# New hand-placed instruction orders for the first pairs of the up projection on the tensor, scalar, vector and sync engines

A Trainium2 kernel in raw Bass, reviewed for correctness before it was run.

## The reference

~~~python
import jax, jax.numpy as jnp
from jax import lax
import numpy as np
import math
D_MODEL = 1024
BATCH = 1
SEQ = 1024
DEPTH = 1
D_MIX = D_MODEL
D_POOL = D_MIX // 2
POOL_WINDOWS = (2, 4, 8, 16)
N_POOL_GROUPS = len(POOL_WINDOWS)
POOL_GROUP = D_POOL // N_POOL_GROUPS
HEAD_DIM = 64
D_ATTN = D_MIX - D_POOL
N_HEADS = D_ATTN // HEAD_DIM
N_KV_HEADS = 2
GQA_GROUP = N_HEADS // N_KV_HEADS
D_KV = N_KV_HEADS * HEAD_DIM
WINDOW = 128
BLOCK = 128
IN_WIDTHS = (D_POOL, D_POOL, D_ATTN, D_KV, D_KV, D_ATTN)
D_IN = sum(IN_WIDTHS)
EPS = 1e-6
NEG_INF = -1e30
def rmsnorm(x, gain):
    x32 = x.astype(jnp.float32)
    y = x32 * lax.rsqrt(jnp.mean(x32 * x32, axis=-1, keepdims=True) + EPS) * gain.astype(jnp.float32)
    return y.astype(x.dtype)
def alibi_slopes():
    return jnp.exp2(-8.0 * jnp.arange(1, N_HEADS + 1, dtype=jnp.float32) / N_HEADS)
def pool_mixer(u, w_grp, scale):
    B, S, _ = u.shape
    u32 = u.astype(jnp.float32).reshape(B, S, N_POOL_GROUPS, POOL_GROUP)
    csum = jnp.cumsum(u32, axis=1)
    csum = jnp.concatenate([jnp.zeros_like(csum[:, :1]), csum], axis=1)
    pos = jnp.arange(1, S + 1, dtype=jnp.float32)
    means = []
    for g, w in enumerate(POOL_WINDOWS):
        c = csum[:, :, g]
        lo = jnp.concatenate([jnp.zeros_like(c[:, :w - 1]), c[:, :S + 1 - w]], axis=1)
        count = jnp.minimum(pos, float(w))[None, :, None]
        means.append((c[:, 1:] - lo) / count)
    pooled = jnp.stack(means, axis=2) - u32
    mixed = jnp.einsum('bsgc,gcd->bsgd', pooled.astype(u.dtype), w_grp)
    return mixed.reshape(B, S, D_POOL) * scale
def swa_sink_attention(q, k, v, sinks):
    B, S, _ = q.shape
    NB = S // BLOCK
    q = q.reshape(B, NB, BLOCK, N_KV_HEADS, GQA_GROUP, HEAD_DIM)
    k = k.reshape(B, NB, BLOCK, N_KV_HEADS, HEAD_DIM)
    v = v.reshape(B, NB, BLOCK, N_KV_HEADS, HEAD_DIM)
    def with_prev(t):
        prev = jnp.concatenate([jnp.zeros_like(t[:, :1]), t[:, :-1]], axis=1)
        return jnp.concatenate([prev, t], axis=2)
    kb, vb = with_prev(k), with_prev(v)
    scores = jnp.einsum('bnqhgd,bnkhd->bnhgqk', q, kb).astype(jnp.float32) * (HEAD_DIM ** -0.5)
    qi = jnp.arange(BLOCK)[:, None]
    kj = jnp.arange(2 * BLOCK)[None, :]
    dist = qi + BLOCK - kj
    in_win = (dist >= 0) & (dist < WINDOW)
    key_exists = (jnp.arange(NB)[:, None, None] > 0) | (kj >= BLOCK)[None]
    valid = in_win[None] & key_exists
    slopes = alibi_slopes().reshape(N_KV_HEADS, GQA_GROUP)
    bias = -slopes[:, :, None, None] * dist.astype(jnp.float32)
    scores = jnp.where(valid[None, :, None, None], scores + bias, NEG_INF)
    sink = jnp.broadcast_to(sinks.astype(jnp.float32).reshape(N_KV_HEADS, GQA_GROUP, 1, 1),
                            scores.shape[:-1] + (1,))
    probs = jax.nn.softmax(jnp.concatenate([scores, sink], axis=-1), axis=-1)[..., :-1]
    out = jnp.einsum('bnhgqk,bnkhd->bnqhgd', probs.astype(v.dtype), vb)
    return out.reshape(B, S, D_ATTN)
def first_inputs(seed: int = 0) -> dict:
    key = jax.random.key(seed)
    ks = jax.random.split(key, 9)
    x = jax.random.normal(ks[0], (BATCH, SEQ, D_MODEL), jnp.float32)
    w_in = jax.random.normal(ks[1], (DEPTH, D_MODEL, D_IN), jnp.float32) * D_MODEL ** -0.5
    pool_w = jax.random.normal(ks[2], (DEPTH, N_POOL_GROUPS, POOL_GROUP, POOL_GROUP), jnp.float32) * POOL_GROUP ** -0.5
    pool_scale = 1.0 + 0.1 * jax.random.normal(ks[3], (DEPTH, D_POOL), jnp.float32)
    attn_sinks = 0.5 * jax.random.normal(ks[4], (DEPTH, N_HEADS), jnp.float32)
    w_out = jax.random.normal(ks[5], (DEPTH, D_MIX, D_MODEL), jnp.float32) * D_MIX ** -0.5
    norm_pre = 1.0 + 0.1 * jax.random.normal(ks[6], (DEPTH, D_MODEL), jnp.float32)
    norm_post = 1.0 + 0.1 * jax.random.normal(ks[7], (DEPTH, D_MODEL), jnp.float32)
    return {"x": x, "w_in": w_in, "pool_w": pool_w, "pool_scale": pool_scale,
            "attn_sinks": attn_sinks, "w_out": w_out, "norm_pre": norm_pre, "norm_post": norm_post}
def first_block(x, w_in, pool_w, pool_scale, attn_sinks, w_out, norm_pre, norm_post):
    splits = [int(s) for s in np.cumsum(IN_WIDTHS)[:-1]]
    for layer in range(DEPTH):
        h = rmsnorm(x, norm_pre[layer])
        proj = h @ w_in[layer]
        pool_u, pool_gate, q, k, v, attn_gate = jnp.split(proj, splits, axis=-1)
        pool_out = pool_mixer(pool_u, pool_w[layer], pool_scale[layer]) * jax.nn.silu(pool_gate)
        attn_out = swa_sink_attention(q, k, v, attn_sinks[layer]) * jax.nn.silu(attn_gate)
        y = jnp.concatenate([pool_out, attn_out], axis=-1) @ w_out[layer]
        x = x + rmsnorm(y, norm_post[layer])
    return x
CHUNK = 64
Q_BLOCK = 128
H_FOX = 8
H_CHK = 8
W_FOX = H_FOX * HEAD_DIM
W_CHK = H_CHK * HEAD_DIM
LEFT_CHUNKS = 8
MAX_REL = 128
N_REL = 2 * MAX_REL + 1
N_BRANCH = 2
D_FF = 4 * D_MODEL
NEG = -1e30
N_IN = 3 * W_FOX + H_FOX + 3 * W_CHK + N_BRANCH * D_MODEL
SPLITS = tuple(np.cumsum([W_FOX, W_FOX, W_FOX, H_FOX, W_CHK, W_CHK, W_CHK]).tolist())
def rms_norm(x, g):
    xf = x.astype(jnp.float32)
    y = xf * lax.rsqrt(jnp.mean(xf * xf, axis=-1, keepdims=True) + EPS)
    return (y * g.astype(jnp.float32)).astype(x.dtype)
def to_heads(t, h):
    b, s, _ = t.shape
    return t.reshape(b, s, h, HEAD_DIM).transpose(0, 2, 1, 3)
def from_heads(t):
    b, h, s, d = t.shape
    return t.transpose(0, 2, 1, 3).reshape(b, s, h * d)
def forgetting_attention(q, k, v, log_f):
    b, h, s, d = q.shape
    nblk = s // Q_BLOCK
    scale = 1.0 / math.sqrt(d)
    c = jnp.cumsum(log_f, axis=-1)
    qb = q.reshape(b, h, nblk, Q_BLOCK, d).transpose(2, 0, 1, 3, 4)
    cb = c.reshape(b, h, nblk, Q_BLOCK).transpose(2, 0, 1, 3)
    key_pos = jnp.arange(s, dtype=jnp.int32)
    def block(args):
        qi, ci, i = args
        sc = jnp.einsum('bhqd,bhkd->bhqk', qi, k, preferred_element_type=jnp.float32)
        sc = sc * scale + ci[..., None] - c[:, :, None, :]
        tq = i * Q_BLOCK + jnp.arange(Q_BLOCK, dtype=jnp.int32)
        mask = key_pos[None, :] <= tq[:, None]
        sc = jnp.where(mask, sc, NEG)
        p = jax.nn.softmax(sc, axis=-1).astype(v.dtype)
        return jnp.einsum('bhqk,bhkd->bhqd', p, v)
    out = lax.map(block, (qb, cb, jnp.arange(nblk, dtype=jnp.int32)))
    return out.transpose(1, 2, 0, 3, 4).reshape(b, h, s, d)
def chunk_band_attention(q, k, v, rel_bias):
    b, h, s, d = q.shape
    nblk = s // Q_BLOCK
    scale = 1.0 / math.sqrt(d)
    pad = LEFT_CHUNKS * CHUNK
    band = pad + Q_BLOCK
    kp = jnp.pad(k, ((0, 0), (0, 0), (pad, 0), (0, 0)))
    vp = jnp.pad(v, ((0, 0), (0, 0), (pad, 0), (0, 0)))
    qb = q.reshape(b, h, nblk, Q_BLOCK, d).transpose(2, 0, 1, 3, 4)
    def block(args):
        qi, i = args
        p0 = i * Q_BLOCK
        kb = lax.dynamic_slice_in_dim(kp, p0, band, axis=2)
        vb = lax.dynamic_slice_in_dim(vp, p0, band, axis=2)
        tq = p0 + jnp.arange(Q_BLOCK, dtype=jnp.int32)
        sk = p0 - pad + jnp.arange(band, dtype=jnp.int32)
        cq = tq // CHUNK
        ck = sk // CHUNK
        valid = (sk[None, :] >= 0) & (ck[None, :] <= cq[:, None]) & (ck[None, :] >= cq[:, None] - LEFT_CHUNKS)
        rel = jnp.clip(tq[:, None] - sk[None, :], -MAX_REL, MAX_REL) + MAX_REL
        bias = rel_bias[:, rel].astype(jnp.float32)
        sc = jnp.einsum('bhqd,bhkd->bhqk', qi, kb, preferred_element_type=jnp.float32)
        sc = jnp.where(valid, sc * scale + bias[None], NEG)
        p = jax.nn.softmax(sc, axis=-1).astype(vb.dtype)
        return jnp.einsum('bhqk,bhkd->bhqd', p, vb)
    out = lax.map(block, (qb, jnp.arange(nblk, dtype=jnp.int32)))
    return out.transpose(1, 2, 0, 3, 4).reshape(b, h, s, d)
def second_inputs(seed: int = 0) -> dict:
    key = jax.random.key(seed)
    ks = jax.random.split(key, 14)
    nrm = lambda k, shape, fan_in: jax.random.normal(k, shape, jnp.float32) * (fan_in ** -0.5)
    x = jax.random.normal(ks[0], (BATCH, SEQ, D_MODEL), jnp.float32)
    norm1 = 1.0 + 0.02 * jax.random.normal(ks[1], (DEPTH, D_MODEL), jnp.float32)
    w_in = nrm(ks[2], (DEPTH, D_MODEL, N_IN), D_MODEL)
    forget_bias = jnp.linspace(1.0, 6.0, H_FOX, dtype=jnp.float32)[None, :] + 0.1 * jax.random.normal(ks[3], (DEPTH, H_FOX), jnp.float32)
    rel_bias = 0.5 * jax.random.normal(ks[4], (DEPTH, H_CHK, N_REL), jnp.float32)
    w_branch_a = nrm(ks[5], (DEPTH, W_FOX, D_MODEL), W_FOX)
    w_branch_b = nrm(ks[6], (DEPTH, W_CHK, D_MODEL), W_CHK)
    w_out = nrm(ks[7], (DEPTH, D_MODEL, D_MODEL), D_MODEL)
    norm2 = 1.0 + 0.02 * jax.random.normal(ks[8], (DEPTH, D_MODEL), jnp.float32)
    w_up = nrm(ks[9], (DEPTH, D_MODEL, D_FF), D_MODEL)
    w_down = nrm(ks[10], (DEPTH, D_FF, D_MODEL), D_FF)
    final_norm = 1.0 + 0.02 * jax.random.normal(ks[11], (D_MODEL,), jnp.float32)
    return {"x": x, "norm1": norm1, "w_in": w_in, "forget_bias": forget_bias,
            "rel_bias": rel_bias, "w_branch_a": w_branch_a, "w_branch_b": w_branch_b,
            "w_out": w_out, "norm2": norm2, "w_up": w_up, "w_down": w_down,
            "final_norm": final_norm}
def second_block(x, norm1, w_in, forget_bias, rel_bias, w_branch_a, w_branch_b,
              w_out, norm2, w_up, w_down, final_norm):
    for l in range(DEPTH):
        h = rms_norm(x, norm1[l])
        proj = h @ w_in[l]
        qa, ka, va, fa, qc, kc, vc, gates = jnp.split(proj, SPLITS, axis=-1)
        log_f = jax.nn.log_sigmoid((fa + forget_bias[l]).astype(jnp.float32))
        log_f = log_f.transpose(0, 2, 1)
        o_a = from_heads(forgetting_attention(to_heads(qa, H_FOX), to_heads(ka, H_FOX),
                                              to_heads(va, H_FOX), log_f))
        o_b = from_heads(chunk_band_attention(to_heads(qc, H_CHK), to_heads(kc, H_CHK),
                                              to_heads(vc, H_CHK), rel_bias[l]))
        g_a, g_b = jnp.split(jax.nn.sigmoid(gates), N_BRANCH, axis=-1)
        merged = g_a * (o_a @ w_branch_a[l]) + g_b * (o_b @ w_branch_b[l])
        x = x + merged @ w_out[l]
        h2 = rms_norm(x, norm2[l])
        x = x + jnp.square(jax.nn.relu(h2 @ w_up[l])) @ w_down[l]
    return rms_norm(x, final_norm)
def setup_inputs(seed=0):
    out = dict(first_inputs(seed))
    for name, value in second_inputs(seed + 1).items():
        if name != "x":
            out[name + "_2"] = value
    return out
def reference(
    x, w_in, pool_w, pool_scale, attn_sinks, w_out, norm_pre, norm_post, norm1_2, w_in_2,
    forget_bias_2, rel_bias_2, w_branch_a_2, w_branch_b_2, w_out_2, norm2_2, w_up_2, w_down_2,
    final_norm_2,
):
    x = first_block(
        x, w_in, pool_w, pool_scale, attn_sinks, w_out, norm_pre, norm_post,
    )
    return second_block(
        x, norm1_2, w_in_2, forget_bias_2, rel_bias_2, w_branch_a_2, w_branch_b_2, w_out_2,
        norm2_2, w_up_2, w_down_2, final_norm_2,
    )
_drawn_inputs = setup_inputs
def setup_inputs(seed=0):
    import zlib
    import numpy as np
    out = dict(_drawn_inputs(seed))
    spreads = {}
    factors = {'attn_sinks': 5.432,
     'norm1_2': 8.0,
     'rel_bias_2': 3.264,
     'norm2_2': 3.597,
     'final_norm_2': 2.673}
    for name, (base, spread) in spreads.items():
        noise = np.random.default_rng([zlib.crc32(name.encode()), seed]).standard_normal(out[name].shape)
        drawn = base * np.exp(spread * noise) if base else spread * noise
        out[name] = __import__('jax').numpy.asarray(drawn.astype(out[name].dtype))
    for name, factor in factors.items():
        out[name] = (out[name] * factor).astype(out[name].dtype)
    return out
~~~

## The kernel before

This version passed the check below.

Parts that the change does not touch are left out, as marked.

~~~python
from contextlib import ExitStack
import concourse.bass as bass
from concourse import mybir
F32 = mybir.dt.float32
F32R = mybir.dt.float32r
BF16 = mybir.dt.bfloat16
ALU = mybir.AluOpType
FN = mybir.ActivationFunctionType
AX = mybir.AxisListType
P = 128
S = 1024
D = 1024
NT = S // P
KT = D // P
EPS = 1e-6
NEG = -1e30
LOWEST = -3.0e38
POOL_ORDER = (3, 2, 1, 0)
POOL_SLOT = (0, 1, 3, 2)
STEP_ORDER = (3, 0, 2, 1)
SLAB_OF_MERGED = (3, 1, 2, 4, 5, 6, 7, 0)
FILL = (0.3, 0.3, 0.4)
HALVES = ((0, 0), (1, 0), (0, 1))
# ... lines 24 to 196 left out
class Memory:
    def __init__(self, nc, ctx, ins, out, scratch):
# ... lines 199 to 203 left out
        self.u_d = nc.dram_tensor("scratch_u", (4, 7, P, 4, 512), F32, kind="Internal").ap()
        def sb(name, shape, dt):
            return ctx.enter_context(nc.sbuf_tensor(name, shape, dt))
        def both(name, words):
            with nc.sbuf_tensor(name + "f", [P, words], F32) as f:
# ... lines 209 to 224 left out
        self.banks = [ctx.enter_context(nc.psum_tensor(f"b{i}", [P, 512], F32))[:] for i in range(8)]
# ... lines 226 to 228 left out
        def sem(name):
            return Sem(name, ctx.enter_context(nc.semaphore(name)))
# ... lines 231 to 250 left out
        XF, YF, WF, XR, YR, WR = self.XF, self.YF, self.WF, self.XR, self.YR, self.WR
# ... lines 252 to 296 left out
        low, high = [XR[:, i * 8192:i * 8192 + 8192].rearrange("p (k l t) -> p k l t", k=4, l=2) for i in range(2)]
        self.B11, self.T1 = low[:, :, :, 0:512], low[:, :, :, 512:1024]
        self.B21, self.B22 = high[:, :, :, 0:512], high[:, :, :, 512:1024]
        self.T2, self.T3, self.T4 = quarters(YR[:, 8192:12288]), quarters(WR[:, 0:4096]), quarters(YR[:, 0:4096])
        plain = XF[:, 0:8192].rearrange("p (k l t) -> p k l t", k=4, l=2)
        self.plain = {"B11": plain[:, :, :, 0:512], "T1": plain[:, :, :, 512:1024], "T2": quarters(YF[:, 8192:12288]),
                      "T3": quarters(WF[:, 0:4096]), "T4": quarters(YF[:, 0:4096])}
        self.slots = [self.stage[:, i, :] for i in range(3)] + [YF[:, 14336:15360]]
        self.sums = YF[:, 4096:6144]
# ... lines 306 to 314 left out
        self.sf = [self.stage[:, 0:2, :].rearrange("p a (k t) -> p (a k) t", k=2), four(WF[:, 8192:10240])]
        self.room_s, self.room_t = [self.T1, self.B22], [self.B21, self.T2]
        self.half0 = [self.plain["B11"], quarters(YF[:, 12288:16384])]
        self.half1 = quarters(self.ring_f[:, 0:4096])
# ... lines 319 to 413 left out
FIRST_STEPS, FIRST_QUOTA, SWA_QUOTA, SWA_TAIL = 10, 7, 4.5, 2
LEAD, ATT_QUOTA, LAST_QUOTA, ATT_TAIL, FIXED_KEYS = 6, 48, 37, 3, 2
DENSE_BANKS = (0, 1, 2, 3, 4, 7)
TURN_BANKS, SCORE_BANKS, OUT_BANKS = (5, 6), (2, 3), (4, 7)
ATT_TURN_BANKS, ATT_OUT_BANK = (5, 6, 7), 4
NATURAL_BANKS = ((0, 1), (2, 3), (4, 7))
# ... lines 420 to 424 left out
def tensor_program(pe, m, at, note, units, swa, att):
# ... lines 426 to 436 left out
    def turn_rows(stage, t, h, banks):
        for part in range(2):
# ... lines 439 to 447 left out
            if stage == "f" and t > 3:
                freed[b] = ("B22 low", t) if part else ("T1 first", t)
            else:
                freed[b] = ("ht", stage, t, part)
# ... lines 452 to 638 left out
    def natural(stage, names, acts, ready, turned):
        def part(t, n):
# ... lines 641 to 654 left out
            if n == KT - 1:
                freed[b0] = freed[b1] = ("post", stage, t)
                note.bank["nat", stage, t] = (b0, b1)
            if t == NT - 1:
# ... lines 659 to 845 left out
    for kind, i in up_order("PE"):
        p, q, r = P_BANKS[i % 3], Q_BANKS[i % 2], R_BANKS[i % 2]
        if kind == "tile" and i == 7:
            turn_rows("f", 7, m.ht3[1], TURN_BANKS)
        elif kind == "P1":
            pe.wait_ge(*at["low", "a", i])
            pe.wait_ge(*at["ht", "f", 3, 1])
            pe.wait_ge(*at[freed[p]])
            seventh("P1", i, m.room_a[i % 2], 0, m.B11, p, True)
        elif kind == "P2":
            pe.wait_ge(*at[freed[q]])
            seventh("P2", i, m.room_a[i % 2], 4, m.B21, q, True)
            freed[q] = ("C11", i)
        elif kind == "P5":
            pe.wait_ge(*at["low", "s12", i])
            pe.wait_ge(*at["T1 low", 7])
            pe.wait_ge(*at[freed[r]])
            seventh("P5", i, m.room_s12[i % 2], 0, m.T1, r, True)
        elif kind == "P6":
            pe.wait_ge(*at["T2 low", 7])
            pe.wait_ge(*at["r1", i])
            seventh("P6", i, m.room_s12[i % 2], 4, m.T2, p, False)
        elif kind == "P3":
            pe.wait_ge(*at["low", "s43", i])
            pe.wait_ge(*at["B22 low", 7])
            pe.wait_ge(*at["z5", i])
            seventh("P3", i, m.room_s43, 0, m.B22, r, False)
            freed[r] = ("C12", i)
        elif kind == "P7":
            pe.wait_ge(*at["T3 low", 7])
            pe.wait_ge(*at["u2", i])
            seventh("P7", i, m.room_s43, 4, m.T3, p, False)
        elif kind == "P4":
            pe.wait_ge(*at["low", "a22", i])
            for t in range(4, NT):
                pe.wait_ge(*at["T4 low", t])
            pe.wait_ge(*at["C22", i])
            seventh("P4", i, m.room_a22[i % 2], 0, m.T4, p, False)
            freed[p] = ("C21", i)
    for n in range(28):
        kind = DOWN_ORDER[n % 7]
        pe.wait_ge(*at["low S", n])
        pe.wait_ge(*at["low T", n])
        for t in range(4):
            b = (DOWN_BANKS if kind in ("P1", "P6", "P7", "P4") else OTHER_DOWN_BANKS)[t]
            pe.wait_ge(*at[freed[b]])
            for k in range(4):
                for i, (ls, lt) in enumerate(((0, 0), (0, 1), (1, 0))):
                    own, other = m.room_s[n % 2][:, k, ls, block(t)], m.room_t[n % 2][:, k, lt, :]
                    if kind in ("P1", "P2", "P5"):
                        sent = pe.matmul(m.banks[b], own, other, k == 0 and i == 0, k == 3 and i == 2)
                    else:
                        sent = pe.matmul_onto(m.banks[b], own, other, k == 3 and i == 2)
            sent.then_inc(m.p_dense, ("back", n, t))
            note.bank["back", n, t] = b
            freed[b] = ("added", n, t)
def up_order(engine):
    tensor = [("P1", 0), ("P2", 0), ("P1", 1), ("tile", 7), ("P2", 1), ("P5", 0), ("P6", 0), ("P3", 0), ("P7", 0),
            ("P5", 1), ("P6", 1), ("P3", 1), ("P1", 2), ("P7", 1), ("P5", 2), ("P2", 2), ("P6", 2), ("P3", 2),
            ("P4", 0), ("P4", 1)]
    scalar = [("post", 7), ("P1", 0), ("s12", 0), ("B22", 7), ("T1", 7), ("T2", 7), ("P1", 1), ("C11", 0), ("T3", 7),
            ("s43", 0), ("P5", 0), ("a22", 0), ("P6", 0), ("s12", 1), ("C12", 0), ("P5", 1), ("s43", 1), ("P7", 0),
            ("a", 2), ("P6", 1), ("C11", 1), ("a22", 1), ("C12", 1), ("s12", 2), ("P1", 2), ("T4", 4), ("P5", 2),
            ("P7", 1), ("T4", 5), ("s43", 2), ("T4", 6), ("P6", 2), ("T4", 7), ("a", 3), ("s12", 3), ("P4", 0),
            ("C12", 2), ("C11", 2), ("P4", 1), ("a22", 2)]
    vector = [("post", 7), ("T1", 6), ("T2", 6), ("mean", 7), ("T3", 6), ("row", 7), ("s12f", 0), ("C11", 0),
            ("tile T1", 7), ("tile T2", 7), ("T1", 7), ("s12", 0), ("tile T3 first", 7), ("T2", 7), ("tile B22", 7),
            ("s43f", 0), ("tile T3", 7), ("T3", 7), ("s43", 0), ("a22", 0), ("s12f", 1), ("s12", 1), ("C12", 0),
            ("s43f", 1), ("P7", 0), ("s43", 1), ("a", 2), ("US", 0), ("C11", 1), ("a22", 1), ("s12f", 2), ("C12", 1),
            ("s12", 2), ("T4f", 4), ("P7", 1), ("T4", 4), ("T4f", 5), ("s43f", 2), ("T4", 5), ("T4f", 6), ("s43", 2),
            ("T4", 6), ("T4f", 7), ("a", 3), ("s12f", 3), ("s12", 3), ("T4", 7), ("U4", 0), ("US", 1), ("C12", 2),
            ("C11", 2), ("U4", 1), ("a22", 2)]
    sync = [("post", 7), ("C11", 0), ("a22", 0), ("US", 0), ("C11", 1), ("a22", 1), ("U4", 0), ("US", 1), ("C11", 2),
            ("U4", 1), ("a22", 2)]
    out = {"PE": tensor, "ACT": scalar, "DVE": vector, "SP": sync}[engine][:]
    for i in range(3, PAIRS):
        out += [("P1", i), ("P7", i - 1), ("P5", i), ("s43f", i), ("US", i - 1), ("P2", i), ("C11", i), ("s43", i),
                ("P4", i - 1), ("U4", i - 1)]
        if i < PAIRS - 1:
            out += [("a", i + 1), ("P6", i), ("s12f", i + 1), ("P3", i), ("C12", i), ("s12", i + 1), ("a22", i)]
        else:
            out += [("prepS", 0), ("P6", i), ("a22", i), ("P3", i), ("C12", i), ("P7", i), ("prepT", 0), ("US", i),
                    ("P4", i), ("U4", i)]
    return out
PAIRS = 16
DOWN_ORDER = ("P1", "P5", "P6", "P3", "P7", "P2", "P4")
STORED = ("A11", "A12", "A22", "S1", "S2", "S3", "S4")
SHARE_OF = {"P1": "A11", "P2": "A12", "P3": "S4", "P4": "A22", "P5": "S1", "P6": "S2", "P7": "S3"}
P_BANKS, Q_BANKS, R_BANKS = (0, 4, 5), (1, 7), (2, 3)
DOWN_BANKS, OTHER_DOWN_BANKS = (6, 4, 5, 1), (7, 2, 3, 0)
def last_group(n):
    return 1
def scalar_program(act, m, at, note, units, swa, att):
    def split_high(place):
        for u in note.prepared.get(place, ()):
            room = note.room[u.name]
            hi, _ = parts_of(u, room)
            act.wait_ge(*at["staged", u.name])
            for key in note.room_free[u.name]:
                act.wait_ge(*at[key])
            act.activation(hi, staged(m, u), FN.Copy).then_inc(m.a_w, ("high", u.name))
    def turned_high(stage, t, dst, parts=(0, 1)):
        for part in parts:
            b = note.bank["turned", stage, t, part]
            view = dst[:, part * 8192:(part + 1) * 8192].rearrange("p (k l t) -> p k l t", k=4, l=2)
            act.wait_ge(*at["turned", stage, t, part])
            act.activation(view[:, :, 0, block(t)], m.banks[b].rearrange("p (k t) -> p k t", k=4), FN.Copy).then_inc(
                m.a_hi, ("ht high", stage, t, part))
    def evac_k(name, dst, h, room_free):
        b = note.bank[name, h]
        act.wait_ge(*at["dense", name, h])
        act.wait_ge(*at[room_free])
        for j in range(2):
            rows = slice(64 * j, 64 * j + 64)
            sent = act.activation(dst[rows, j, 0, half(h)], m.banks[b][rows, :], FN.Copy)
        sent.then_inc(m.a_ev, ("k high", name, h))
    def evac_q(name, dst, h, room_free):
        b = note.bank[name, h]
        act.wait_ge(*at["dense", name, h])
# ... lines 965 to 986 left out
    def square(stage, t, h, r, free):
        slot = {"in": 0, "c": 2, "f": 3}[stage]
        act.wait_ge(*at[("post", "out2", t) if stage == "f" else ("x row", stage, t)])
        act.wait_ge(*at[free])
        act.activation(h, r, FN.Square, acc=m.ssq[:, slot, t, 0:1]).then_inc(m.a_ev, ("square", stage, t))
# ... lines 992 to 1048 left out
    def evac_u(n, g, h):
        act.wait_ge(*at["dense", f"u{g}", h])
        act.wait_ge(*at["top", "swa", 15 if n == 0 else 31])
        act.wait_ge(*at["pool mean", n - 2] if n > 1 else (None, 0))
        act.activation(m.U[n % 2][:, half(h)], m.banks[note.bank[f"u{g}", h]], FN.Copy).then_inc(
            m.a_ev, ("free", f"u{g}", h))
# ... lines 1055 to 1088 left out
    def pooled_high(n):
        g = POOL_ORDER[n]
        act.wait_ge(*at["pool mean", n])
        act.wait_ge(*at["mix", n - 1, 1] if n else (None, 0))
        act.activation(m.pooled[:, 0, :], m.SS[(g + 1) % 2], FN.Copy).then_inc(m.a_hi, ("pooled high", n))
# ... lines 1094 to 1113 left out
    def post_y(t):
# ... lines 1115 to 1119 left out
        else:
            act.wait_ge(*at["mlow", 3, 1])
            act.wait_ge(*at["pool mean", 3])
            act.wait_ge(*at["dense", "pg0", 1])
        for j, b in enumerate((b0, b1)):
# ... lines 1125 to 1315 left out
    def tile_high(t):
        b = note.bank["turned", "f", t, 1]
        act.wait_ge(*at["turned", "f", t, 1])
        act.activation(m.B22[:, :, 0, block(t - 4)], m.banks[b].rearrange("p (k t) -> p k t", k=4), FN.Copy).then_inc(
            m.a_hi, ("B22 high", t))
    def sum_high(name, room, t):
        act.wait_ge(*at[f"{name} full", t])
# ... lines 1323 to 1335 left out
    def weights_high(part, i):
        slot_a, slot_b = m.slots[2 * i % 4], m.slots[(2 * i + 1) % 4]
        if part == "a":
            room, src = m.room_a[i % 2][:, 0:1024], slot_a
            free = ("P2", i - 2) if i > 1 else ("nat", "out2", 7, 0) if i else ("dense", "br7a", 1)
            act.wait_ge(*at["up loaded", i, 0])
            act.wait_ge(*at["merged sum", 7, 1])
        elif part == "s12":
            room, src = m.room_s12[i % 2][:, 0:1024], m.sums[:, 0:1024]
            free = ("P6", i - 2) if i > 1 else ("nat", "out2", 7, 2)
            act.wait_ge(*at["s12 sums", i])
        elif part == "s43":
            room, src, free = m.room_s43[:, 0:1024], m.sums[:, 1024:2048], ("P7", i - 1) if i else ("nat", "out2", 7, 7)
            act.wait_ge(*at["s43 sums", i])
        else:
            room, src, free = m.room_a22[i % 2][:, 0:512], slot_b[:, 512:1024], ("P4", i - 2) if i > 1 else ("h", "f", 7)
            act.wait_ge(*at["nat", "out2", 7, 7])
            act.wait_ge(*at["up loaded", i, 1])
# ... lines 1354 to 1361 left out
    def prep_high(n, which):
        c, kind = n // 7, DOWN_ORDER[n % 7]
        act.wait_ge(*at[("back", n - 2, 3) if n > 1 else (("P3" if which == "S" else "P6") if n else
                                                          ("P5" if which == "S" else "P2"), PAIRS - 1)])
        if which == "S":
            act.wait_ge(*at["share loaded", n])
# ... lines 1368 to 1372 left out
    for t in (4, 5, 6):
        if t == 6:
            weights_high("a", 1)
        tile_high(t)
        sum_high("T1", m.T1, t)
        sum_high("T2", m.T2, t)
        sum_high("T3", m.T3, t)
        if t < 6:
            square_f(t + 1, ("turned", "f", t - 1, 1))
    for kind, i in up_order("ACT"):
        p, r = P_BANKS[i % 3], R_BANKS[i % 2]
        if kind == "post":
            square_f(7, ("turned", "f", 5, 1))
        elif kind == "B22":
            tile_high(i)
        elif kind in ("T1", "T2", "T3", "T4"):
            sum_high(kind, {"T1": m.T1, "T2": m.T2, "T3": m.T3, "T4": m.T4}[kind], i)
        elif kind == "P1":
            act.wait_ge(*at["P1", i])
            act.wait_ge(*at[("C11", i - 1) if i else ("x2 stored", 6)])
            act.activation(m.r1, m.banks[p], FN.Copy).then_inc(m.a_ev, ("r1", i))
        elif kind == "C11":
            relu_square("A11", i, m.ua11, m.ua11, ("C11", i), None)
        elif kind == "P5":
            act.wait_ge(*at["P5", i])
            act.wait_ge(*at[("C22", i - 1) if i else ("x2 stored", 5)])
            act.activation(m.z5, m.banks[r], FN.Copy).then_inc(m.a_ev, ("z5", i))
        elif kind == "P6":
            act.wait_ge(*at["P6", i])
            act.wait_ge(*at["C12", i - 1] if i else at["x2 stored", 6])
            act.activation(m.u2, m.banks[p], FN.Copy).then_inc(m.a_ev, ("u2", i))
        elif kind == "C12":
            relu_square("A21", i, m.ua21, m.ua21, ("C12", i), None)
        elif kind == "P7":
            relu_square("A22", i, m.ua22, m.ua22, ("C22", i), None)
        elif kind == "P4":
            relu_square("A12", i, m.ua12, m.banks[p], ("P4", i), ("kept", "A12", i - 1) if i else ("turned", "f", 7, 1))
        elif kind in ("a", "s12", "s43", "a22"):
            weights_high(kind, i)
        elif kind == "prepS":
            prep_high(0, "S")
        elif kind == "prepT":
            prep_high(0, "T")
    first = {"P1": m.c11, "P5": m.c22, "P6": m.c12, "P4": m.c21}
    def last_square(t, half):
        cs = slice(half * 512, half * 512 + 512)
# ... lines 1419 to 1423 left out
    for n in range(28):
# ... lines 1425 to 1428 left out
        for t in range(4):
            if c == 0 and kind in first:
                act.wait_ge(*at["back", n, t])
                if t == 0:
                    act.wait_ge(*at["P4", PAIRS - 1])
                    for name in STORED:
                        act.wait_ge(*at["kept", name, PAIRS - 1])
                act.activation(first[kind][:, t, :], m.banks[note.bank["back", n, t]], FN.Copy).then_inc(
                    m.a_ev, ("added", n, t))
            elif c == 3 and kind in ("P3", "P7", "P2", "P4"):
                act.wait_ge(*at["added", n, t])
                last_square(t if kind in ("P3", "P2") else 4 + t, int(kind in ("P3", "P7")))
def back_source(m, c, kind):
    return {"P1": m.half0[c % 2][:, :, 0, :], "P2": m.half1[:, :, 0, :], "P3": m.half1[:, :, 1, :], "P5": m.t12,
            "P6": m.t12, "P7": m.half0[c % 2][:, :, 1, :], "P4": m.half1[:, :, 0, :]}[kind]
def back_ready(c, kind):
    return {"P1": ("B11 of", c), "P2": ("B21 of", c), "P3": ("B22 of", c), "P5": ("T1 of", c), "P6": ("T2 of", c),
            "P7": ("T3 of", c), "P4": ("T4 of", c)}[kind]
def score_room(m, s):
    step = s.step
# ... lines 1449 to 1451 left out
def vector_program(dve, m, at, note, units, swa, att):
# ... lines 1453 to 1467 left out
    def mean_square(stage, slot, t, parts=1):
        s = m.ssq[:, slot, t, :]
        dve.wait_ge(*at["square", stage, t])
        if parts == 2:
            dve.tensor_tensor(s[:, 0:1], s[:, 0:1], s[:, 1:2], ALU.add).then_inc(m.v_sm, ("square sum", stage, t))
            dve.wait_ge(*at["square sum", stage, t])
        dve.tensor_scalar(s[:, 2:3], s[:, 0:1], 1.0 / D, ALU.mult, EPS, ALU.add).then_inc(m.v_sm, ("mean square", stage, t))
    def k_low(name, dst, h, room_free):
        b = note.bank[name, h]
# ... lines 1477 to 1510 left out
    def in_row(t, halves=((0, 1024),)):
        dve.wait_ge(*at["rstd", "in", t])
        dve.wait_ge(*at["x row", "in", t])
        for i, (c0, c1) in enumerate(halves):
            dve.wait_ge(*at["gain0", i if len(halves) > 1 else 1])
# ... lines 1516 to 1622 left out
    def pool_mean(n):
# ... lines 1624 to 1641 left out
        dve.wait_ge(*at["pool start", n])
        dve.tensor_tensor(o[:, 0:w], o[:, 0:w], u[:, 0:w], ALU.subtract).then_inc(m.v_ev, ("pool mean", n))
    def pooled_low(n):
        g = POOL_ORDER[n]
# ... lines 1646 to 1685 left out
    def post_y(t):
        b0, b1 = note.bank["nat", "out1", t]
        y, r = m.yn[t % 2], m.xr[t % 3]
        dve.wait_ge(*at["rstd", "y", t])
        dve.wait_ge(*at["post gain"])
        dve.wait_ge(*at["x row", "c", t - 2] if t > 1 else (None, 0))
        for j, b in enumerate((b0, b1)):
            sent = dve.scalar_tensor_tensor(y[:, half(j)], m.banks[b], m.ssq[:, 1, t, 3:4], m.gpost[:, half(j)],
                                            ALU.mult, ALU.mult)
        sent.then_inc(m.v_ev, ("post", "out1", t))
        dve.wait_ge(*at["post", "out1", t])
        dve.wait_ge(*at["x again", t])
        dve.tensor_tensor(r, r, y, ALU.add).then_inc(m.v_ev, ("x row", "c", t))
    def row_h2(t):
        dve.wait_ge(*at["rstd", "c", t])
# ... lines 1701 to 1899 left out
    def post_f(t):
# ... lines 1901 to 1904 left out
        dve.tensor_tensor(r[:, 0:512], r[:, 0:512], m.banks[b0], ALU.add)
        dve.tensor_tensor(r[:, 512:1024], r[:, 512:1024], m.banks[b1], ALU.add).then_inc(m.v_ev, ("post", "out2", t))
    def row_h3(t):
        dve.wait_ge(*at["rstd", "f", t])
        dve.wait_ge(*at["gain2"])
        dve.scalar_tensor_tensor(m.ht3[t % 2], m.xf[t % 3], m.ssq[:, 3, t, 3:4], m.g2, ALU.mult, ALU.mult).then_inc(
            m.v_ev, ("h", "f", t))
    def tile(t, part):
        b0, b1 = [m.banks[note.bank["turned", "f", t, x]].rearrange("p (k t) -> p k t", k=4) for x in range(2)]
        at_t = block(t - 4)
        t1, t2, t3 = [m.plain[name][:, :, 1, at_t] for name in ("T1", "T2", "T3")]
        high, low = [f32(m.B11[:, :, part, at_t]) for part in range(2)]
        if part == "T1":
            dve.wait_ge(*at["turned", "f", t, 0])
            dve.wait_ge(*at["ht", "f", t - 4, 0])
            dve.tensor_tensor(t1, b0, high, ALU.subtract).then_inc(m.v_lo, ("T1 first", t))
            dve.wait_ge(*at["T1 first", t])
            dve.tensor_tensor(t1, t1, low, ALU.subtract).then_inc(m.v_lo, ("T1 full", t))
        elif part == "T2":
            dve.wait_ge(*at["T1 full", t])
            dve.wait_ge(*at["turned", "f", t, 1])
            dve.wait_ge(*at["B22 high", t])
            dve.tensor_tensor(t2, b1, t1, ALU.subtract).then_inc(m.v_lo, ("T2 full", t))
        elif part == "B22":
            dve.wait_ge(*at["B22 high", t])
            dve.tensor_tensor(m.B22[:, :, 1, at_t], b1, f32(m.B22[:, :, 0, at_t]), ALU.subtract).then_inc(
                m.v_lo, ("B22 low", t))
        elif part == "T3 first":
            dve.wait_ge(*at["T2 full", t])
            dve.tensor_tensor(t3, t2, high, ALU.subtract).then_inc(m.v_lo, ("T3 first", t))
        else:
            dve.wait_ge(*at["T3 first", t])
            dve.tensor_tensor(t3, t3, low, ALU.subtract).then_inc(m.v_lo, ("T3 full", t))
    def sum_low(name, room, t):
        hi, lo = room[:, :, 0, block(t - 4)], room[:, :, 1, block(t - 4)]
        dve.wait_ge(*at[f"{name} high", t])
        if name == "T1":
            dve.wait_ge(*at["T2 full", t])
        elif name == "T2":
            dve.wait_ge(*at["T3 first", t])
        dve.tensor_tensor(lo, m.plain[name][:, :, 1, block(t - 4)], f32(hi), ALU.subtract).then_inc(
            m.v_lo, (f"{name} low", t))
# ... lines 1947 to 1967 left out
    def weights_low(part, i):
        slot_a, slot_b = m.slots[2 * i % 4], m.slots[(2 * i + 1) % 4]
        room, src = {"a": (m.room_a[i % 2], slot_a), "s12": (m.room_s12[i % 2], m.sums[:, 0:1024]),
                     "s43": (m.room_s43, m.sums[:, 1024:2048]), "a22": (m.room_a22[i % 2], slot_b[:, 512:1024])}[part]
        n = 512 if part == "a22" else 1024
        dve.wait_ge(*at["high", part, i])
        dve.tensor_tensor(room[:, n:2 * n], src, f32(room[:, 0:n]), ALU.subtract).then_inc(m.v_w, ("low", part, i))
    def sums_12(i):
        slot_a, slot_b = m.slots[2 * i % 4], m.slots[(2 * i + 1) % 4]
        dve.wait_ge(*at["up loaded", i, 0])
        dve.wait_ge(*at["up loaded", i, 1])
        dve.wait_ge(*at[("low", "s12", i - 1) if i else ("nat", "out2", 7, 5)])
        dve.wait_ge(*at["s43 sums", i - 1] if i else (None, 0))
        dve.tensor_tensor(m.sums[:, 0:512], slot_b[:, 0:512], slot_b[:, 512:1024], ALU.add).then_inc(m.v_w, ("S1", i))
        dve.wait_ge(*at["S1", i])
        dve.tensor_tensor(m.sums[:, 512:1024], m.sums[:, 0:512], slot_a[:, 0:512], ALU.subtract).then_inc(
            m.v_w, ("s12 sums", i))
    def sums_43(i):
        slot_a, slot_b = m.slots[2 * i % 4], m.slots[(2 * i + 1) % 4]
        dve.wait_ge(*at["s12 sums", i])
        dve.wait_ge(*at[("low", "s43", i - 1) if i else ("nat", "out2", 7, 5)])
        dve.tensor_tensor(m.sums[:, 1024:1536], slot_a[:, 512:1024], m.sums[:, 512:1024], ALU.subtract)
        dve.tensor_tensor(m.sums[:, 1536:2048], slot_a[:, 0:512], slot_b[:, 0:512], ALU.subtract).then_inc(
            m.v_w, ("s43 sums", i))
    def prep_low(n, which):
        c, kind = n // 7, DOWN_ORDER[n % 7]
# ... lines 1994 to 1997 left out
    for t in (4, 5, 6):
        if t > 4:
            post_f(t)
            sum_low("T1", m.T1, t - 1)
            sum_low("T2", m.T2, t - 1)
            mean_square("f", 3, t)
            sum_low("T3", m.T3, t - 1)
            row_h3(t)
        if t == 6:
            weights_low("a", 1)
        for part in ("T1", "T2", "T3 first", "B22", "T3"):
            tile(t, part)
    for kind, i in up_order("DVE"):
        p, q, r = P_BANKS[i % 3], Q_BANKS[i % 2], R_BANKS[i % 2]
        if kind == "post":
            post_f(7)
        elif kind == "mean":
            mean_square("f", 3, i)
        elif kind == "row":
            row_h3(i)
        elif kind[:5] == "tile ":
            tile(i, kind[5:])
        elif kind in ("T1", "T2", "T3", "T4"):
            sum_low(kind, {"T1": m.T1, "T2": m.T2, "T3": m.T3, "T4": m.T4}[kind], i)
        elif kind == "C11":
            dve.wait_ge(*at["P2", i])
            dve.wait_ge(*at["r1", i])
            dve.wait_ge(*at["kept", "A11", i - 1] if i else at["x2 stored", 5])
            dve.wait_ge(*at["S3 of", i - 1] if i else (None, 0))
            dve.tensor_tensor(m.ua11, m.r1, m.banks[q], ALU.add).then_inc(m.v_ev, ("C11", i))
        elif kind == "C12":
            dve.wait_ge(*at["P3", i])
            dve.wait_ge(*at["u2", i])
            dve.wait_ge(*at["kept", "S3", i - 1] if i else at["turned", "f", 7, 1])
            dve.tensor_tensor(m.ua21, m.u2, m.banks[r], ALU.add).then_inc(m.v_ev, ("C12", i))
        elif kind == "P7":
            dve.wait_ge(*at["P7", i])
            dve.wait_ge(*at["z5", i])
            dve.wait_ge(*at["kept", "A22", i - 1] if i else at["x2 stored", 7])
            dve.tensor_tensor(m.ua22, m.z5, m.banks[p], ALU.add).then_inc(m.v_ev, ("C22", i))
        elif kind == "US":
            dve.wait_ge(*at["A22", i])
            dve.wait_ge(*at["kept", "S1", i - 1] if i else at["x2 stored", 7])
# ... lines 2041 to 2045 left out
            dve.tensor_tensor(m.ua21, m.ua11, m.ua21, ALU.subtract).then_inc(m.v_o, ("S3 of", i))
        elif kind == "U4":
            dve.wait_ge(*at["A12", i])
            dve.wait_ge(*at["S2 of", i])
            dve.wait_ge(*at["kept", "S4", i - 1] if i else at["turned", "f", 7, 1])
            dve.tensor_tensor(m.us4, m.ua12, m.us2, ALU.subtract).then_inc(m.v_o, ("S4 of", i))
        elif kind in ("a", "s12", "s43", "a22"):
            weights_low(kind, i)
        elif kind == "s12f":
            sums_12(i)
        elif kind == "s43f":
            sums_43(i)
        elif kind == "T4f":
            at_t = block(i - 4)
            hi, lo = [m.plain["T4"][:, :, part, at_t] for part in range(2)]
            dve.wait_ge(*at["T2 low", i])
            dve.wait_ge(*at["nat", "out2", 7, 7])
            dve.tensor_tensor(hi, f32(m.B21[:, :, 0, at_t]), f32(m.T2[:, :, 0, at_t]), ALU.subtract)
            dve.tensor_tensor(lo, f32(m.B21[:, :, 1, at_t]), f32(m.T2[:, :, 1, at_t]), ALU.subtract).then_inc(
                m.v_lo, ("T4 parts", i))
            dve.wait_ge(*at["T4 parts", i])
            dve.tensor_tensor(lo, hi, lo, ALU.add).then_inc(m.v_lo, ("T4 full", i))
        elif kind == "prepS":
            prep_low(0, "S")
# ... lines 2070 to 2072 left out
    def added(n, t):
# ... lines 2074 to 2077 left out
        dve.wait_ge(*at["back", n, t])
        dve.wait_ge(*at[{"P1": ("added", n - 2, t), "P2": ("added", n - 5, t), "P6": ("added", n - 6, t),
                         "P3": ("added", n - 1, t), "P5": ("added", n - 4, t), "P7": ("added", n - 3, t),
                         "P4": ("added", n - 7, t)}[kind]])
# ... lines 2082 to 2090 left out
    def quarter_sum(name, c):
        b11, b12 = m.half0[c % 2][:, :, 0, :], m.half0[c % 2][:, :, 1, :]
        b21, b22 = m.half1[:, :, 0, :], m.half1[:, :, 1, :]
        if name == "T1":
            dve.wait_ge(*at["B11 of", c])
            dve.wait_ge(*at["B12 of", c])
            if c:
                dve.wait_ge(*at["T4 of", c - 1])
                dve.wait_ge(*at["low T", 7 * c - 5])
            else:
                dve.wait_ge(*at["P6", PAIRS - 2])
            dve.tensor_tensor(m.t12, b12, b11, ALU.subtract).then_inc(m.v_o, ("T1 of", c))
        elif name == "T2":
            dve.wait_ge(*at["B22 of", c])
            dve.wait_ge(*at["T1 of", c])
            dve.wait_ge(*at["low T", 7 * c + 1])
            dve.tensor_tensor(m.t12, b22, m.t12, ALU.subtract).then_inc(m.v_o, ("T2 of", c))
        elif name == "T3":
            dve.wait_ge(*at["T1 of", c])
            dve.tensor_tensor(b12, b22, b12, ALU.subtract).then_inc(m.v_o, ("T3 of", c))
        else:
            dve.wait_ge(*at["B21 of", c])
            dve.wait_ge(*at["T2 of", c])
            dve.wait_ge(*at["low T", 7 * c + 5])
            dve.tensor_tensor(b21, b21, m.t12, ALU.subtract).then_inc(m.v_o, ("T4 of", c))
    def row_out(t):
        mean_square("end", 4, t, 2)
# ... lines 2118 to 2173 left out
def gpsimd_program(pool, m, at, note, units, swa, att):
    def rstd(stage, slot, t):
        s = m.ssq[:, slot, t, :]
        pool.wait_ge(*at["mean square", stage, t])
        pool.wait_ge(*at["cleared"])
        pool.tensor_tensor(s[:, 3:4], s[:, 2:3], m.mhalf, ALU.pow).then_inc(m.g_r, ("rstd", stage, t))
# ... lines 2180 to 2273 left out
def sync_program(sp, m, at, note, units, swa, att):
# ... lines 2275 to 2302 left out
    def x_row(t):
        sp.dma_start(m.xt[t % 7], m.x[0][rows(t), :]).then_inc(m.d_x[t], ("x row", "in", t), 16)
    sp.dma_start(m.gain_row, m.norm_pre[0:1, :]).then_inc(m.d_gain[0], "gain_row", 16)
    for t in range(4):
# ... lines 2307 to 2330 left out
    sp.wait_ge(*at["pooled", 3])
    sp.wait_ge(*at["pool mean", 3])
    sp.wait_ge(*at["mix", 3, 1])
    sp.dma_start(m.gpost, m.norm_post[0:1, :].partition_broadcast(P)).then_inc(m.d_gain[0], "post gain", 16)
    sp.dma_start(m.g1, m.norm1_2[0:1, :].partition_broadcast(P)).then_inc(m.d_gain[1], "gain1", 16)
    def x_again(t):
        sp.dma_start(m.xr[t % 3], m.x[0][rows(t), :]).then_inc(m.d_x[t % 3], ("x again", t), 16)
    def x1_store(t):
        sp.wait_ge(*at["x row", "c", t])
        sp.dma_start(m.x1_d[rows(t), :], m.xr[t % 3]).then_inc(m.d_sp[t % 3], ("x1 stored", t), 16)
        if t + 3 < NT:
# ... lines 2342 to 2364 left out
    sp.wait_ge(*at["turned", "c", 6, 1])
    sp.wait_ge(*at["post", "out1", 7])
    load_bias(0)
    load_bias(1)
# ... lines 2369 to 2396 left out
    def x2_store(t):
        sp.wait_ge(*at["post", "out2", t])
        sp.dma_start(m.x1_d[rows(t), :], m.xf[t % 3]).then_inc(m.d_sp[t % 3], ("x2 stored", t), 16)
        if t + 3 < NT:
# ... lines 2401 to 2437 left out
    for kind, i in up_order("SP"):
# ... lines 2439 to 2452 left out
        elif kind == "a22" and i < PAIRS - 2:
            sp.wait_ge(*at["low", "a", i])
            sp.wait_ge(*at["low", "a22", i])
            sp.wait_ge(*at["s43 sums", i])
            up_tile(i + 2, 0)
            up_tile(i + 2, 1)
        elif kind == "s43" and i == PAIRS - 2:
            sp.wait_ge(*at["low", "a", i])
            sp.wait_ge(*at["s43 sums", i])
            share(0, slice(0, 2))
        elif kind == "P6" and i == PAIRS - 2:
            sp.wait_ge(*at["P2", i])
            share(1)
        elif kind == "a22" and i == PAIRS - 2:
            sp.wait_ge(*at["low", "a22", i])
            share(0, slice(2, 4))
        elif kind == "P2" and i == PAIRS - 1:
            sp.wait_ge(*at["P1", i])
            down_quarter(0, "B11")
        elif kind == "s43" and i == PAIRS - 1:
            down_quarter(0, "B12")
        elif kind == "P3" and i == PAIRS - 1:
            sp.wait_ge(*at["P6", i])
            down_quarter(0, "B22")
    def x2_again(dst, t0, h, sem, key):
        sp.wait_ge(*at["x2 stored", t0 + 3])
        sp.dma_start(dst, m.x1_d[t0 * P:(t0 + 4) * P, half(h)].rearrange("(t p) c -> p t c", p=P)).then_inc(sem, key, 16)
    for n in range(28):
# ... lines 2481 to 2484 left out
        if n == 1:
            sp.wait_ge(*at["P6", PAIRS - 1])
            down_quarter(0, "B21")
            sp.wait_ge(*at["P4", PAIRS - 1])
        elif n == 3:
            for name in STORED:
# ... lines 2491 to 2508 left out
        elif x == 4 and c < 3:
            sp.wait_ge(*at["low T", 7 * c + 3])
            sp.wait_ge(*at["T3 of", c])
            down_quarter(c + 1, "B22")
        elif x == 6 and c < 3:
            sp.wait_ge(*at["low T", n])
            down_quarter(c + 1, "B21")
    for t in range(NT):
        for x in range(1 if t < 4 else 2):
            cs = slice(0, 1024) if t < 4 else half(x)
            sp.wait_ge(*at["row out", t, x])
            sp.dma_start(m.out[0][rows(t), cs], m.x2[t][:, cs]).then_inc(m.d_out, ("out", t, x), 16)
    sp.wait_ge(*at["out", NT - 1, 1])
# ... lines 2522 to 2552 left out
_INS = ['x', 'w_in', 'pool_w', 'pool_scale', 'attn_sinks', 'w_out', 'norm_pre', 'norm_post', 'norm1_2', 'w_in_2', 'forget_bias_2', 'rel_bias_2', 'w_branch_a_2', 'w_branch_b_2', 'w_out_2', 'norm2_2', 'w_up_2', 'w_down_2', 'final_norm_2']
_OUTS = [((1, 1024, 1024), 'float32')]
_SCRATCH = [("x1", (1024, 1024)), ("o", (8, 128, 1024)), ("c", (64, 128)), ("ext", (8, 768)), ("band", (8, 128, 769))]
def kernel(**inputs):
# ... lines 2557 to 2562 left out
    for name in _INS:
        a = _np.ascontiguousarray(inputs[name])
        arrays[f"in_{name}_dram"] = a
        args.append(nc.dram_tensor(f"in_{name}_dram", a.shape, _mybir.dt.from_np(a.dtype), kind="ExternalInput").ap())
    for i, (shape, dtype) in enumerate(_OUTS):
        dt = _mybir.dt.from_np(_np.dtype(dtype))
        args.append(nc.dram_tensor(f"out_{i}_dram", shape, dt, kind="ExternalOutput").ap())
    for name, shape in _SCRATCH:
        args.append(nc.dram_tensor(f"scratch_{name}", shape, _mybir.dt.float32, kind="Internal").ap())
# ... lines 2572 to 2575 left out
~~~

## The change

The up projection runs Winograd-style products P1 to P7 over 16 weight pairs, and `up_order` gives each engine its sequence. This version rearranges the prologue for pairs 0 to 2, where tile 7 of the normalised activations and the T1 to T4 sums are still being finished. Weight splits, pair sums and T4 work move forward into idle time, and P4 runs ahead of P6 of pair 2. The arithmetic, the waits and the steady-state loop from pair 3 stay as they are.

~~~diff
--- before.py
+++ after.py
@@ -900,24 +900,24 @@
             note.bank["back", n, t] = b
             freed[b] = ("added", n, t)
 def up_order(engine):
     tensor = [("P1", 0), ("P2", 0), ("P1", 1), ("tile", 7), ("P2", 1), ("P5", 0), ("P6", 0), ("P3", 0), ("P7", 0),
-            ("P5", 1), ("P6", 1), ("P3", 1), ("P1", 2), ("P7", 1), ("P5", 2), ("P2", 2), ("P6", 2), ("P3", 2),
-            ("P4", 0), ("P4", 1)]
-    scalar = [("post", 7), ("P1", 0), ("s12", 0), ("B22", 7), ("T1", 7), ("T2", 7), ("P1", 1), ("C11", 0), ("T3", 7),
-            ("s43", 0), ("P5", 0), ("a22", 0), ("P6", 0), ("s12", 1), ("C12", 0), ("P5", 1), ("s43", 1), ("P7", 0),
-            ("a", 2), ("P6", 1), ("C11", 1), ("a22", 1), ("C12", 1), ("s12", 2), ("P1", 2), ("T4", 4), ("P5", 2),
-            ("P7", 1), ("T4", 5), ("s43", 2), ("T4", 6), ("P6", 2), ("T4", 7), ("a", 3), ("s12", 3), ("P4", 0),
-            ("C12", 2), ("C11", 2), ("P4", 1), ("a22", 2)]
-    vector = [("post", 7), ("T1", 6), ("T2", 6), ("mean", 7), ("T3", 6), ("row", 7), ("s12f", 0), ("C11", 0),
-            ("tile T1", 7), ("tile T2", 7), ("T1", 7), ("s12", 0), ("tile T3 first", 7), ("T2", 7), ("tile B22", 7),
-            ("s43f", 0), ("tile T3", 7), ("T3", 7), ("s43", 0), ("a22", 0), ("s12f", 1), ("s12", 1), ("C12", 0),
-            ("s43f", 1), ("P7", 0), ("s43", 1), ("a", 2), ("US", 0), ("C11", 1), ("a22", 1), ("s12f", 2), ("C12", 1),
-            ("s12", 2), ("T4f", 4), ("P7", 1), ("T4", 4), ("T4f", 5), ("s43f", 2), ("T4", 5), ("T4f", 6), ("s43", 2),
-            ("T4", 6), ("T4f", 7), ("a", 3), ("s12f", 3), ("s12", 3), ("T4", 7), ("U4", 0), ("US", 1), ("C12", 2),
-            ("C11", 2), ("U4", 1), ("a22", 2)]
+            ("P5", 1), ("P6", 1), ("P3", 1), ("P1", 2), ("P7", 1), ("P5", 2), ("P2", 2), ("P3", 2), ("P4", 0),
+            ("P6", 2), ("P4", 1)]
+    scalar = [("post", 7), ("P1", 0), ("s12", 0), ("a22", 0), ("B22", 7), ("T1", 7), ("C11", 0), ("T2", 7),
+            ("s43", 0), ("P1", 1), ("P5", 0), ("T3", 7), ("s12", 1), ("P6", 0), ("C12", 0), ("a", 2), ("s43", 1),
+            ("P7", 0), ("P5", 1), ("a22", 1), ("s12", 2), ("P6", 1), ("C11", 1), ("T4", 4), ("C12", 1), ("P7", 1),
+            ("T4", 5), ("s43", 2), ("P1", 2), ("P5", 2), ("T4", 6), ("a", 3), ("T4", 7), ("s12", 3), ("P4", 0),
+            ("P6", 2), ("P4", 1), ("a22", 2), ("C11", 2), ("C12", 2)]
+    vector = [("T1", 6), ("T2", 6), ("post", 7), ("s12f", 0), ("mean", 7), ("s43f", 0), ("T3", 6), ("row", 7),
+            ("s12", 0), ("C11", 0), ("tile T1", 7), ("tile T2", 7), ("T1", 7), ("tile T3 first", 7), ("tile B22", 7),
+            ("T2", 7), ("a22", 0), ("tile T3", 7), ("s43", 0), ("s12f", 1), ("T3", 7), ("s12", 1), ("C12", 0),
+            ("s43f", 1), ("T4f", 4), ("P7", 0), ("s43", 1), ("a", 2), ("US", 0), ("s12f", 2), ("T4f", 5), ("a22", 1),
+            ("C11", 1), ("C12", 1), ("s12", 2), ("T4f", 6), ("P7", 1), ("s43f", 2), ("T4f", 7), ("s43", 2), ("T4", 4),
+            ("s12f", 3), ("T4", 5), ("s12", 3), ("T4", 6), ("T4", 7), ("U4", 0), ("a", 3), ("US", 1), ("C11", 2),
+            ("U4", 1), ("a22", 2), ("C12", 2)]
     sync = [("post", 7), ("C11", 0), ("a22", 0), ("US", 0), ("C11", 1), ("a22", 1), ("U4", 0), ("US", 1), ("C11", 2),
-            ("U4", 1), ("a22", 2)]
+            ("a22", 2), ("U4", 1)]
     out = {"PE": tensor, "ACT": scalar, "DVE": vector, "SP": sync}[engine][:]
     for i in range(3, PAIRS):
         out += [("P1", i), ("P7", i - 1), ("P5", i), ("s43f", i), ("US", i - 1), ("P2", i), ("C11", i), ("s43", i),
                 ("P4", i - 1), ("U4", i - 1)]
~~~

## The check

The check is the build for the chip, then a run in the instruction-level simulator with its race detector on. The run must end, and the outputs must be finite and agree with the reference within bounds. The ways it can end:

A. it passes
B. a data race: two accesses to the same memory (SBUF, PSUM or DRAM) that nothing orders, a PSUM bank conflict among them
C. a semaphore race: a wait that different increments can meet, or an increment or clear that is not ordered with a wait and can change what the wait sees
D. deadlock or hang: instructions wait on each other for ever, whether the build finds the cycle, the simulator stops, or the run times out
E. NaN or inf turns up in an output or on the way
F. wrong values: finite, but they differ from the reference by more than the check allows
G. a read of memory that was never written or still holds another tile's data, or an access out of bounds
H. the build refuses the kernel: no space, an operand or instruction that the hardware rules do not allow, or a check of the builder such as low-precision accumulation
I. the chip stops the program with an error

## The review, before the run

Only list order changes, so the risks are a wait cycle between engines and a hazard that the old order happened to cover.

**Item set.** Each new list holds the same (kind, pair) items as the old one, so increment counts are unchanged.

**Deadlock, start.** DVE reaches `("row", 7)` after `post 7`, `s12f 0`, `mean 7`, `s43f 0` and `T3 6`. These need ACT only up to its preloop and `post 7`. ACT's early `a22 0` waits for `("h", "f", 7)`, which is that row, so it is released. PE `tile 7` follows P1 0, P2 0 and P1 1, none of which needs tile 7. `tile T1`, ACT `B22`/`T1` and DVE `tile T2` then alternate without a cycle.

**Deadlock, middle.**
- ACT `a 2` needs the tile loaded by SP `a22 0`, which needs DVE `a22 0` and ACT `C11 0`; both are earlier.
- DVE `s12f 3` needs SP `a22 1`, which needs DVE `a22 1`, ten places earlier.
- P4 0 needs T4 low 4..7. DVE finishes these before `U4 0`, and ACT has every `T4` before its `P4 0`.

**Deadlock, end.**
- ACT `P4 1` needs `kept A12 0` from SP `U4 0`, which waits at most for DVE `U4 0`.
- DVE `C12 2` needs P3 2, u2 2 (ACT `P6 2`) and `kept S3 1` (SP `US 1`); all precede it.
- SP `a22 2` before `U4 1` needs DVE `a22 2`, which follows DVE `U4 1`. That waits for `kept S4 0`, already issued. No cycle found.

**PSUM.** P banks are 0, 4, 5 for pairs 0, 1, 2.
- P6, P7 and P4 accumulate only after `r1`, `u2` and `C22`.
- P3 2 moves before P6 2 but uses bank 2 and waits for `z5`.
- P1 3 on bank 0 waits for `freed` = `("C21", 0)`, set by P4 0 earlier in PE order.
- P5 4 waits for C12 2.
- Tile 7's second bank is released by `B22 low`, and DVE still runs `tile T2` before `tile B22`.

**In-place sums.** `T1 7` follows `tile T2 7`, and `T2 7` follows `tile T3 first 7`; both also wait explicitly. The T4 temporaries wait for `T2 low` and `nat out2 7 7`.

**Weight rooms and staging.** Rooms are freed by P2, P6, P7 and P4, still the last reader in each case. `sums` is guarded by `low s12`, `low s43` and `s43 sums`. `up_tile(i + 2)` waits for all slot readers.

**U buffers.**
- r1, z5 and u2 wait for C11, C22 and C12 of the previous pair.
- ua11 waits for `kept A11` and `S3 of`; ua21 waits for `kept S3`.
- us2 is rewritten in `US 1`, after `U4 0` in DVE order.
- ACT still does C11 and C12 before P7 of each pair, so `A22` covers A11 and A21.

**Least trusted place: `ua12`.** ACT `P4 1` rewrites it, while DVE `U4 0` reads it in `m.ua12, m.us2, ALU.subtract`. The visible guard is `("kept", "A12", i - 1)`.

Formerly ACT ran `C12 2` and `C11 2` before `P4 1`. Both wait for DVE work after `U4 0`, so the read was covered. Now `P4 1` follows `P4 0` and `P6 2`, and PE's P4 1 waits only for DVE results before `U4 0`.

The order therefore hangs on SP `U4` storing A12 after `S4 of`, or on a wait inside `relu_square`; neither body is shown. If the store waits for A12 alone, this is a race. The neighbouring buffers carry explicit reuse waits even within one engine, which favours a guard here, but no shown line closes it. From pair 2 on, later DVE waits cover it.

**Numerics and build.** Same operands, same accumulation groups and same shapes. P3 and P6 of pair 2 go to different banks, so no sum changes order.

Chances: A 0.56, B 0.33, C 0.02, D 0.05, E 0.005, F 0.015, G 0.01, H 0.005, I 0.005.

Forecast: A

## The result

The version failed with a data race.

~~~text
RaceCondition: Single-core race (core 0)
WRITE(Wf) without proper synchronization with prior op READ(Wf) which is DVE instruction #1811, but this WRITE is only synchronized with DVE instructions through #1810.
Prior Instruction I-16476 : DVE TensorTensor wait:S[a_ev]>=263 out=[dt.float32@Yf_set+12800:[[16384, 128], [1, 512]]] in=[dt.float32@Wf_set+7680:[[10240, 128], [1, 512]], dt.float32@Yf_set+12288:[[16384, 128], [1, 512]]] op=AluOpType.subtract  update:S[v_o]++1
Current Instruction I-12384 : ACT Activation wait:S[d_u1]>=16 out=[dt.float32@Wf_set+7680:[[10240, 128], [1, 512]]] in=[dt.float32@b4_set:[[512, 128], [1, 512]], 0, 1, 0] func=ActivationFunctionType.Relu  update:S[a_ev]++1
~~~

## The repair

A later version passed the same check. Against the failing version:

~~~diff
--- before.py
+++ after.py
@@ -1400,18 +1400,20 @@
         elif kind == "P6":
             act.wait_ge(*at["P6", i])
             act.wait_ge(*at["C12", i - 1] if i else at["x2 stored", 6])
             act.activation(m.u2, m.banks[p], FN.Copy).then_inc(m.a_ev, ("u2", i))
         elif kind == "C12":
             relu_square("A21", i, m.ua21, m.ua21, ("C12", i), None)
         elif kind == "P7":
             relu_square("A22", i, m.ua22, m.ua22, ("C22", i), None)
         elif kind == "P4":
+            if i:
+                act.wait_ge(*at["S4 of", i - 1])
             relu_square("A12", i, m.ua12, m.banks[p], ("P4", i), ("kept", "A12", i - 1) if i else ("turned", "f", 7, 1))
         elif kind in ("a", "s12", "s43", "a22"):
             weights_high(kind, i)
         elif kind == "prepS":
             prep_high(0, "S")
         elif kind == "prepT":
             prep_high(0, "T")
     first = {"P1": m.c11, "P5": m.c22, "P6": m.c12, "P4": m.c21}
     def last_square(t, half):
~~~

## Why

**The two instructions.** The prior DVE instruction subtracts `Yf_set+12288` from `Wf_set+7680` into `Yf_set+12800` and updates `v_o`. That is the `U4` line, `dve.tensor_tensor(m.us4, m.ua12, m.us2, ALU.subtract).then_inc(m.v_o, ("S4 of", i))`, so `ua12` is 512 words at `Wf_set+7680`.

The current ACT instruction is a Relu from `b4_set` into the same words. Among the up-projection branches, only `P4` passes a bank to `relu_square`: `relu_square("A12", i, m.ua12, m.banks[p], ...)`. Bank 4 is `P_BANKS[1]`, so the pair number is 1 modulo 3. The orders below leave only pair 1 exposed, so the write is `P4 1` and the read is `U4 0`.

**What orders them.** The `P4` line names one reuse guard, `("kept", "A12", i - 1)`. The Relu carries a single wait, `S[d_u1]>=16`, which fits that key. It says that pair 0's A12 has been stored. By the tool's account it does not also cover the DVE read, so the store does not wait for `S4 of`.

**The old order.** ACT ran `("P4", 0), ("C12", 2), ("C11", 2), ("P4", 1)`. DVE ran `("T4", 7), ("U4", 0), ("US", 1), ("C12", 2), ("C11", 2)`. ACT's C12 2 and C11 2 wait for the DVE steps of the same name, which follow `U4 0` on DVE. The read was covered by accident of position.

**The new order.** ACT runs `("P4", 0), ("P6", 2), ("P4", 1), ("a22", 2), ("C11", 2), ("C12", 2)`. The cover now comes after the write. ACT's `P6 2` waits for PE and for `C12 1`, which DVE does before `U4 0`. PE's P4 1 waits for `low a22 1`, the T4 lows and `C22 1`, all before `U4 0`.

The latest DVE step that ACT knows of is `T4 low 7`, through PE's P4 0. DVE runs `("T4", 7), ("U4", 0)` back to back. That fits "only synchronized with DVE instructions through #1810", with `U4 0` as #1811.

**Later pairs.** Before `P4 2`, ACT has waited for DVE's C11 3, which follows `U4 1`. From pair 3 the shared list puts `("C11", i)` before `("P4", i-1)`, and for the last pair's own P4 it puts that pair's `("C12", i)` between the previous `U4` and the P4, so each earlier `U4` is covered.

**The repair.** It adds `act.wait_ge(*at["S4 of", i - 1])` for every pair after the first. That key is incremented by the reading instruction itself, so the overwrite cannot start before the read has completed. This cures the missing dependence; the new order is kept, and that version passed.

It adds no cycle. For pair 1 the waiter is ACT's `P4 1`. The holder, DVE's `U4 0`, waits for A12 of pair 0 (from ACT's earlier `P4 0`), `S2 of` pair 0 and tile 7's turn. For later pairs the wait repeats an order that already holds. No other line changed between the two versions, so the rest of the reordering is not at fault.

**Not settled.** The run stopped at the race report, so it does not show whether any value came out wrong. The SP lines that issue the A12 store are left out; what they wait for is inferred from the tool's message.

## On a chip

Yes, potentially: ACT and DVE are independent engines, and the Trainium skill's architecture page calls unsynchronised concurrent access to the same memory a real hazard. If ACT got ahead, `U4 0` would subtract from pair 1's values, so pair 0's S4 would be silently wrong. Nothing shown says how often; the Relu waits for the store to complete, which may usually leave DVE time to read.

## The review in hindsight

The review named the cause exactly: `ua12`, written by ACT's `P4 1`, read by DVE's `U4 0`, and no longer covered by `C12 2` and `C11 2`. It then forecast A at 0.56 against 0.33 for B.

The step that went wrong is "The neighbouring buffers carry explicit reuse waits even within one engine, which favours a guard here". That assumed care taken elsewhere also reached this buffer.

One of those neighbours points the other way. The C11 branch rewrites `ua11` behind two waits: `at["kept", "A11", i - 1]` for the store and `at["S3 of", i - 1]` for the DVE reader. There, `kept` alone is not relied on to cover DVE's read. After pair 0 the `P4` line's one reuse guard is `("kept", "A12", i - 1)`, and it names no `S4 of`. With the old cover shown to be gone, that contrast should have put B first.

The bodies of `relu_square` and of the SP `U4` branch are left out, so certainty was not available. The deadlock walk agrees with the repaired run, and the remark that pair 2 onward is covered agrees with the orders.

## What to carry to other kernels

When instructions are reordered on several engines, list every reader of each reused buffer and find the wait that covers each one. A wait for a buffer's store does not by itself cover another engine's read of that buffer. A read that was safe only because unrelated waits stood before the overwrite can lose its cover when those steps move. Put the wait on the reader's own completion, as the repair does, so that the order no longer depends on position.
